# A change to a kernel

A Trainium2 kernel in raw Bass. Each change is traced through the code before it is run; then its result is given, and at the end why.

## The inputs

From the reference program:

~~~python
D_MODEL = 1024
BATCH = 1
SEQ = 128
DEPTH = 1
DEC_BATCH = 1
DEC_SEQ = 512
PAST_LEN = 128
GRID_W = 64
N_HEADS = 8
N_KV_HEADS = 2
GROUP = N_HEADS // N_KV_HEADS
HEAD_DIM = 64
ATTN_WIDTH = N_HEADS * HEAD_DIM
KV_WIDTH = N_KV_HEADS * HEAD_DIM
WINDOW = 128
BLOCK = 128
ROPE_THETA = 10000.0
AXIS_DIM = HEAD_DIM // 2
AXIS_FREQS = AXIS_DIM // 2
CONV_CH = D_MODEL - ATTN_WIDTH
CONV_K = 31
CONV_PAD = CONV_K // 2
IN_WIDTH = ATTN_WIDTH + 2 * KV_WIDTH + 2 * CONV_CH
MIX_WIDTH = ATTN_WIDTH + CONV_CH
N_KEYS = 128
N_EXPERTS = N_KEYS * N_KEYS
PEER_HEADS = 8
PEER_QDIM = 256
PEER_HALF = PEER_QDIM // 2
PEER_TOPK = 16
PEER_TOKEN_BLOCK = 128
EPS = 1e-6
kernel_name = "hybrid_dit_swa_conformer_peer_step"
_drawn_inputs = setup_inputs
def setup_inputs(seed: int = 0) -> dict:
    key = jax.random.key(seed)
    ks = jax.random.split(key, 24)
    f = jnp.float32
    n = lambda k, shape, s: jax.random.normal(k, shape, f) * s
    return {
        "x_prompt": n(ks[0], (BATCH, SEQ, D_MODEL), 1.0),
        "x_sample": n(ks[1], (DEC_BATCH, DEC_SEQ, D_MODEL), 1.0),
        "cache_k": n(ks[2], (DEC_BATCH, DEPTH, PAST_LEN, N_KV_HEADS, HEAD_DIM), 1.0),
        "cache_v": n(ks[3], (DEC_BATCH, DEPTH, PAST_LEN, N_KV_HEADS, HEAD_DIM), 1.0),
        "c": n(ks[4], (DEC_BATCH, D_MODEL), 1.0),
        "c_ctx": n(ks[5], (D_MODEL,), 1.0),
        "norm1": 1.0 + n(ks[6], (DEPTH, D_MODEL), 0.01),
        "norm2": 1.0 + n(ks[7], (DEPTH, D_MODEL), 0.01),
        "w_ada": n(ks[8], (DEPTH, D_MODEL, 6 * D_MODEL), 0.5 * D_MODEL ** -0.5),
        "b_ada": n(ks[9], (DEPTH, 6 * D_MODEL), 0.02),
        "w_in": n(ks[10], (DEPTH, D_MODEL, IN_WIDTH), D_MODEL ** -0.5),
        "w_out": n(ks[11], (DEPTH, MIX_WIDTH, D_MODEL), MIX_WIDTH ** -0.5),
        "q_norm": 1.0 + n(ks[12], (DEPTH, HEAD_DIM), 0.01),
        "k_norm": 1.0 + n(ks[13], (DEPTH, HEAD_DIM), 0.01),
        "attn_sink": n(ks[14], (DEPTH, N_HEADS), 0.5),
        "conv_dw": n(ks[15], (DEPTH, CONV_K, CONV_CH), CONV_K ** -0.5),
        "conv_dw_b": n(ks[16], (DEPTH, CONV_CH), 0.02),
        "conv_ln_g": 1.0 + n(ks[17], (DEPTH, CONV_CH), 0.01),
        "conv_ln_b": n(ks[18], (DEPTH, CONV_CH), 0.02),
        "conv_pw": n(ks[19], (DEPTH, CONV_CH, CONV_CH), CONV_CH ** -0.5),
        "peer_wq": n(ks[20], (DEPTH, D_MODEL, PEER_HEADS * PEER_QDIM), D_MODEL ** -0.5),
        "peer_keys": n(ks[21], (DEPTH, PEER_HEADS, 2, N_KEYS, PEER_HALF), PEER_HALF ** -0.5),
        "peer_u": n(ks[22], (DEPTH, N_EXPERTS, D_MODEL), D_MODEL ** -0.5),
        "peer_v": n(ks[23], (DEPTH, N_EXPERTS, D_MODEL), 1.0),
    }
def setup_inputs(seed=0):
    import zlib
    import numpy as np
    out = dict(_drawn_inputs(seed))
    spreads = {}
    factors = {'cache_k': 3.197,
     'cache_v': 11.356,
     'norm1': 5.718,
     'norm2': 11.131,
     'q_norm': 8.0,
     'k_norm': 5.518,
     'attn_sink': 8.0,
     'conv_dw_b': 4.348,
     'conv_ln_g': 36.58,
     'conv_ln_b': 17.754}
    for name, (base, spread) in spreads.items():
        noise = np.random.default_rng([zlib.crc32(name.encode()), seed]).standard_normal(out[name].shape)
        drawn = base * np.exp(spread * noise) if base else spread * noise
        out[name] = __import__('jax').numpy.asarray(drawn.astype(out[name].dtype))
    for name, factor in factors.items():
        out[name] = (out[name] * factor).astype(out[name].dtype)
    return out
~~~

## The kernel

This version passes the check below. Parts that the changes do not touch are left out, as marked.

~~~python
from contextlib import ExitStack
import concourse.bass as bass
from concourse import mybir
F32 = mybir.dt.float32
F32R = mybir.dt.float32r
BF16 = mybir.dt.bfloat16
U32 = mybir.dt.uint32
ACT = mybir.ActivationFunctionType
ALU = mybir.AluOpType
AX_X = mybir.AxisListType.X
P = 128
D = 1024
DC = D // P
T_L, T_P = 512, 128
N = T_L + T_P
TILES = N // P
# ... lines 17 to 19 left out
N_DENSE = TILES - N_GATHER
ND = N_DENSE * P
# ... lines 22 to 26 left out
NY = T_L + PAD + T_P
YP = T_L + PAD
# ... lines 29 to 38 left out
RING = 4
N_ADA1, N_IN, N_ADA2, N_PW, N_OUT, N_WQ, N_ADA3 = 16, 14, 24, 4, 8, 16, 8
S_ADA1, S_IN, S_PW, S_OUT, S_WQ, S_ADA3, S_END = 0, 16, 54, 58, 66, 82, 90
# ... lines 42 to 56 left out
M_SH1, M_SC1, M_G1, M_SH2, M_SC2, M_G2 = (8 * i for i in range(6))
# ... lines 58 to 65 left out
NG = ND // TG
QUAD = 4
def attention_units():
    units = []
    for t in (TP, *range(T_L // P)):
        if t == TP:
            spans, m0 = [(0, True, TP, 1)], 2
        elif t == 0:
            spans, m0 = [(0, True, 0, 2), (2, False, 0, 1)], 2
        elif t == T_L // P - 1:
# ... lines 76 to 83 left out
TAP_OPS = TAPS + 1
def build(nc, x_in, wblk, vecs, consts, kctx, vctx, keys, table, ublk, vtab, y_out, o_k, o_v):
    ctx = ExitStack()
    with ctx:
        def sb(name, shape, dt=F32):
            return ctx.enter_context(nc.sbuf_tensor(name, shape, dt))
        def sem(name):
            return ctx.enter_context(nc.semaphore(name))
        x = sb("x", [P, DC, N])
        vec = sb("vec", [P, V_END])
        con = sb("con", [P, C_END])
# ... lines 95 to 100 stand in the diff
        ef = sb("ef", [P, TILES, SLOTS])
        h2tok = sb("h2tok", [P, N_GATHER, D])
        bestf = sb("bestf", [P, TILES, 2, TOP])
        top = sb("top", [P, TILES, TOP])
        topi = sb("topi", [P, TILES, TOP], U32)
        topf = sb("topf", [P, TILES, TOP], BF16)
        den = sb("den", [P, TILES * PH])
        mx, nm, sd, rs, es, rd = (sb(n, [P, 3, 4]) for n in ("mx", "nm", "sd", "rs", "es", "rd"))
        ixr = sb("ixr", [P, 2, 8], U32)
        av, ge, cf = (sb(n, [P, GB]) for n in ("av", "ge", "cf"))
        eT = sb("eT", [P, ND], U32)
        e1T, e2T, gT = (sb(n, [P, ND]) for n in ("e1T", "e2T", "gT"))
        slab = sb("slab", [P, 38400])
        def view(c0, *shape):
            n = 1
            for k in shape:
                n *= k
            flat = slab[:, c0:c0 + n]
            names = "abcd"[:len(shape)]
            if len(shape) == 1:
                return flat
            return flat.rearrange(f"p ({' '.join(names)}) -> p {' '.join(names)}", **dict(zip(names, shape)))
        h = view(0, DC, N)
        ring = view(5120, RING, DC, P)
        keyT = view(9216, SB, P)
        lead = [view(5120 + 1024 * j, DC, P) for j in range(14)] + [view(21872 + 1024 * j, DC, P) for j in range(2)]
        z = view(11264, QK, N)
        GLW = PAD + T_L + PAD + T_P + PAD
        gl = view(14464, CC, GLW)
        y = view(17204, CC, NY)
        sm = (view(19824, 4, 512), view(21872, 4, 512), view(36352, 4, 512))
        diag = view(35328, 2, 4, P)
        pt = view(23920, 2, 4, 4, P)
        mix = view(28016, DC, N)
        vtok = view(33136, TILES, P)
        rb = view(33776, NY)
        rq = view(34432, N)
        kc = view(35072, P)
        vc = view(35200, P)
        zsq = view(28016, QK, N)
# ... lines 141 to 146 stand in the diff
        scr = view(25344, 2, TILES, P)
        hit = view(13824, TILES, CAND, TOP)
        place = view(22784, TILES * TOP * CAND // 2).bitcast(BF16).rearrange("p (t n k) -> p t n k", t=TILES, n=CAND)
        cand, cand2, eid = view(17824, TILES, CAND), view(18080, TILES, CAND), view(35456, TILES, CAND)
        hit_last = view(35712, N_GATHER, CAND, TOP)
        half, half_last = view(22784, TILES, TOP, CAND // 2), view(37312, N_GATHER, TOP, CAND // 2)
        ex = view(18608, TILES, PH, TOP)
        count = view(19248, CAND * TOP // 2).bitcast(BF16).rearrange("p (n k) -> p n k", n=CAND)
        accs = (view(9216, 2, D), view(23552, 2, D))
        e1u, e2u = (view(33792 + n, ND).bitcast(U32) for n in (0, ND))
        gnT, away = view(34560, ND), view(34944, 4, KEYS)
# ... lines 158 to 162 left out
        wgt = view(36864, 4, ND)
# ... lines 164 to 166 left out
        whi, uhi, vhi = split("whi", 0, [P, 2, ND]), split("uhi", 768, [P, 2, DC, P]), split("vhi", 3072, [P, 2, D])
        ulo, vlo, wlo = split("ulo", 5120, [P, 4, DC, P]), split("vlo", 19456, [P, 4, D]), split("wlo", 36864, [P, 4, ND])
        hhi, hlo = split("hhi", 27648, [P, DC, ND]), split("hlo", 30720, [P, DC, ND])
        g_dram = nc.dram_tensor("g_dram", [KEYS // QUAD, P, NG, QUAD * TG], F32).ap()
        psum = ctx.enter_context(nc.psum_tensor("psum", [P, 8, 512], F32))
        def bank(b, n=1):
            return psum[:, b:b + n, :].rearrange("p a n -> p (a n)")
        ld_vec = sem("ld_vec"); ld_x = sem("ld_x"); ld_con = sem("ld_con"); ld_sel = sem("ld_sel"); ld_key = sem("ld_key"); cond_zero = sem("cond_zero"); ones_set = sem("ones_set"); cond_set = sem("cond_set")
        mod_set = sem("mod_set"); row_copied = sem("row_copied"); ada_tp = sem("ada_tp"); blk_done = sem("blk_done")
        squares = sem("squares"); sums = sem("sums"); sums_read = sem("sums_read"); inverse = sem("inverse"); root = sem("root"); piled = sem("piled")
        scaled = sem("scaled"); h_ready = sem("h_ready"); lin_act = sem("lin_act"); lin_dve = sem("lin_dve"); spread = sem("spread")
        znorm = sem("znorm"); rd_set = sem("rd_set"); rot_done = sem("rot_done"); rot_read = sem("rot_read"); qk_ready = sem("qk_ready"); sc_done = sem("sc_done")
        sc_read = sem("sc_read"); mx_ready = sem("mx_ready"); ex_done = sem("ex_done"); p_ready = sem("p_ready"); tp_done = sem("tp_done")
# ... lines 180 to 186 stand in the diff
        g_made = sem("g_made"); g_first = sem("g_first"); g_laid = sem("g_laid"); hsplit = sem("hsplit"); uhi_set = sem("uhi_set"); ulo_set = sem("ulo_set")
        vhi_set = sem("vhi_set"); vlo_set = sem("vlo_set"); act_done = sem("act_done"); gel_set = sem("gel_set"); w_set = sem("w_set")
        whi_set = sem("whi_set"); wlo_set = sem("wlo_set"); out_done = sem("out_done"); row_used = sem("row_used")
        ix_copied = sem("ix_copied"); dots = sem("dots"); gelued = sem("gelued"); coef = sem("coef"); acc_set = sem("acc_set")
        summed = sem("summed"); evacuated = sem("evacuated"); fin_tp = sem("fin_tp"); fin_read = sem("fin_read"); stored = sem("stored")
        kv_stored = sem("kv_stored")
        lead_in = [sem(f"lead_in{i}") for i in range(N_ADA1)]
        ring_in = [sem(f"ring_in{i}") for i in range(RING)]
        u_in, v_in, g_in, g_out = ([sem(f"{n}{i}") for i in range(2)] for n in ("u_in", "v_in", "g_in", "g_out"))
        row_in = [sem(f"row_in{i}") for i in range(GR)]
        block = ctx.enter_context(nc.Block())
# ... lines 198 to 200 left out
        lin, stat = (bank(0, 2), bank(2, 2)), bank(4, 2)
# ... lines 202 to 211 left out
        def _(sp):
            def load(blk, n):
                def one(j, i=None):
                    at = blk + j
                    src = wblk[at] if i is None else wblk[bass.ds(i * RING + at, 1)].rearrange("a p c n -> (a p) c n")
                    sp.wait_ge(blk_done, at - RING + 1 if i is None else i * RING + (at - RING + 1))
                    sp.dma_start(ring[:, at % RING], src).then_inc(ring_in[at % RING], 16)
                whole = n // RING
                with sp.Fori(0, whole) as i:
                    for j in range(RING):
                        one(j, i)
                for j in range(whole * RING, n):
# ... lines 224 to 230 left out
            for j in range(RING):
                sp.wait_ge(blk_done, j + 1)
# ... lines 233 to 235 left out
            load(S_IN + RING, S_OUT - S_IN - RING)
# ... lines 237 to 245 left out
            def load_quad(q_, odd, last=False):
                sp.wait_ge(act_done, 4 * q_ - 2)
                u_pair(0, bass.ds(2 * q_, 1))
                sp.wait_ge(out_done, 4 * q_ - 2)
                v_pair(0, bass.ds(2 * q_, 1))
                sp.wait_ge(act_done, 4 * q_)
                u_pair(1, bass.ds(2 * q_ + 1, 1))
                if not last:
                    sp.wait_ge(w_set, 4 * q_)
                    weights_quad(1 - odd, bass.ds(q_ + 1, 1))
                sp.wait_ge(out_done, 4 * q_)
                v_pair(1, bass.ds(2 * q_ + 1, 1))
# ... lines 258 to 261 left out
            sp.wait_ge(blk_done, S_END)
# ... lines 263 to 267 left out
            sp.wait_ge(g_laid, ND // 4)
# ... lines 269 to 288 left out
        def _(pe):
            def weights(seq, i=None):
                if seq < N_ADA1:
                    pe.wait_ge(lead_in[seq], 16)
                    return lead[seq]
                n = 16 * ((seq - N_ADA1) // RING + 1)
                pe.wait_ge(ring_in[seq % RING], n if i is None else i * 16 + n)
                return ring[:, seq % RING]
            def ada(seq, b, j0=0, j1=ADA_G):
                for j in range(j0, j1):
                    w = weights(seq + j - j0)
# ... lines 300 to 302 left out
                    last.then_inc(blk_done, 1)
# ... lines 304 to 308 left out
            def both(dst, w, src, l0, p0, start, stop):
                pe.matmul(dst[:, 0:512], w, src[:, l0:l0 + T_L], start=start, stop=stop)
                return pe.matmul(dst[:, 512:N], w, src[:, p0:p0 + T_P], start=start, stop=stop)
            def column_sum(src, chunks, k):
                if k:
                    pe.wait_ge(sums_read, k)
                for c in range(chunks):
                    last = both(stat, ones[:], src[:, c, :], 0, T_L, c == 0, c == chunks - 1)
                last.then_inc(sums, 1)
            def linear(dst, w, src, chunks=DC, p0=T_L, fresh=None):
                for c in range(chunks):
                    if fresh is not None:
                        pe.wait_ge(h_ready, fresh + c + 1)
                    last = both(dst, w[:, c, :], src[:, c, :], 0, p0, c == 0, c == chunks - 1)
                last.then_inc(blk_done, 1)
# ... lines 324 to 327 left out
            for g in range(groups1):
                ada(S_ADA1 + ADA_G * g, g)
                if g == 0:
                    pe.wait_ge(squares, 1)
# ... lines 332 to 337 left out
            def spread_root(c):
                pe.wait_ge(sums_read, 2) if c < 1 else pe.wait_ge(znorm, c)
                both(stat, con[0:2 * QK, C_SPREAD + P * c:C_SPREAD + P * (c + 1)], rq[0:2 * QK, :], 0, T_L, True, True).then_inc(spread, 1)
            def rotate(c):
# ... lines 342 to 344 left out
                pe.matmul(psum[:, 6, :], con[:, C_ROT:C_ROT + P], z[:, c, 0:T_L], start=True, stop=True).then_inc(rot_done, 1)
            def root_sums():
                pe.wait_ge(ld_con, 48)
                pe.wait_ge(lin_act, B_QK + 1)
                pe.wait_ge(sums_read, 1)
                for c in range(QK):
                    last = both(stat[0:2 * QK], con[:, C_SUM + 10 * c:C_SUM + 10 * c + 10], zsq[:, c, :], 0, T_L, c == 0, c == QK - 1)
                last.then_inc(sums, 1)
            for b, (kind, _) in enumerate(IN_KINDS):
                if b >= 2:
                    pe.wait_ge(lin_act, b - 1)
                w = weights(in_block(b))
                if kind == "v":
                    for t in range(TILES):
                        for c in range(DC):
                            last = pe.matmul(lin[b % 2][:, t * P:(t + 1) * P], h[:, c, t * P:(t + 1) * P], w[:, c, :],
                                             start=(c == 0), stop=(c == DC - 1))
                    last.then_inc(blk_done, 1)
                elif b == B_LAST:
                    pe.wait_ge(root, 2)
                    spread_root(0)
                    pe.wait_ge(mod_set, N_MID)
                    for c in range(DC):
                        last = both(lin[b % 2], w[:, c, :], h[:, c, :], 0, T_L, c == 0, c == DC - 1)
                        if c == DC - 1:
                            last.then_inc(blk_done, 1)
# ... lines 371 to 373 left out
                else:
                    linear(lin[b % 2], w, h, fresh=None if b else 0)
# ... lines 376 to 427 left out
            def conv_sum(src):
                for c in range(CC):
                    pe.matmul(psum[:, 4, :], ones[:], src[:, c, 0:512], start=(c == 0), stop=(c == CC - 1))
                    last = pe.matmul(psum[:, 5, 0:NY - 512], ones[:], src[:, c, 512:NY], start=(c == 0), stop=(c == CC - 1))
                last.then_inc(sums, 1)
# ... lines 433 to 435 left out
            pe.wait_ge(lin_act, N_IN)
# ... lines 437 to 440 left out
            for un in range(N_UNITS):
# ... lines 442 to 448 left out
                if un == N_UNITS - 1:
                    pe.wait_ge(sums_read, 3)
                    pe.wait_ge(squares, 2)
# ... lines 452 to 456 left out
            pe.wait_ge(attn_ready, N_UNITS)
            for b in range(N_PW):
                if b >= 2:
                    pe.wait_ge(lin_act, N_IN + b - 1)
                linear(lin[b % 2], weights(S_PW + b), y, CC, YP)
            pe.wait_ge(lin_act, N_IN + N_PW)
            def out_blocks(i, first):
                for j in range(RING):
                    pe.wait_ge(lin_dve, max(j - 1, 0) + 1 if first else i * RING + j)
                    linear(lin[j % 2], weights(S_OUT + j, None if first else i), mix)
            pe.wait_ge(mod_set, 1 + N_MID)
# ... lines 468 to 478 stand in the diff
                if i is None:
                    if b >= 2:
                        pe.wait_ge(sk_read, b - 1)
                else:
                    pe.wait_ge(sk_read, i * RING + (b - 1))
                kt = keyT[:, b, :] if i is None else keyT[:, bass.ds(i * RING + b, 1), :].rearrange("p a n -> p (a n)")
                for k, t in enumerate(ORDER):
                    b0 = 4 + 2 * (b % 2) + k // 4
# ... lines 487 to 500 stand in the diff
            key_scores(SB - 1)
            for k in range(N_GATHER):
                t = ORDER[k]
                for half in range(2):
                    for c in range(4):
                        last = pe.transpose(psum[:, 2 * k + half, c * P:(c + 1) * P], h[:, 4 * half + c, t * P:(t + 1) * P], ident)
                    last.then_inc(h2_tp, 1)
            pe.wait_ge(sk_read, SB)
            for g in range(N_ADA3 // ADA_G):
                ada(S_ADA3 + ADA_G * g, 4 + g)
            pe.wait_ge(row_copied, groups1 + (N_ADA2 + N_ADA3) // ADA_G)
# ... lines 512 to 522 left out
            for b in range(ND // 4):
# ... lines 524 to 531 left out
                if b == ND // 8:
                    pe.wait_ge(slot_set, N_DENSE)
                    pe.wait_ge(hsplit, 2)
                    pe.wait_ge(ulo_set, 2)
                if b >= ND // 8:
                    n, c, k = early[b - ND // 8]
                    w, m = ((uhi[:, n], hhi), (uhi[:, n], hlo), (ulo[:, n], hhi))[k]
                    last = pe.matmul(psum[:, n, 0:ND], w[:, c, :], m[:, c, :], start=(c == 0 and k == 0), stop=(c == DC - 1 and k == 2))
                    if c == DC - 1 and k == 2:
                        last.then_inc(act_done, 1)
            def activations(n, jj):
# ... lines 543 to 547 left out
                for c in range(DC):
                    for w, m in ((uhi[:, b], hhi), (uhi[:, b], hlo), (ulo[:, jj % 4], hhi)):
                        last = pe.matmul(psum[:, b, 0:ND], w[:, c, :], m[:, c, :], start=(m_ == 0), stop=(m_ == 3 * DC - 1))
# ... lines 551 to 563 left out
            pe.wait_ge(g_laid, ND // 4)
# ... lines 565 to 586 left out
        def _(act):
            def add_shift(half, col):
                for c in range(DC):
                    act.wait_ge(scaled, DC * half + c + 1)
                    act.activation(h[:, c, 0:T_L], h[:, c, 0:T_L], ACT.Identity, bias=mod[:, col + c, 0:1])
                    act.activation(h[:, c, T_L:N], h[:, c, T_L:N], ACT.Identity, bias=mod[:, col + c, 1:2]).then_inc(h_ready, 1)
# ... lines 593 to 596 left out
            act.activation(h, x[:], ACT.Square).then_inc(squares, 1)
            def copy_rows(done, dst, b):
                act.wait_ge(blk_done, done)
                act.copy(dst, psum[:, b, :]).then_inc(row_copied, 1)
            groups1 = N_ADA1 // ADA_G
            for g in range(groups1):
                copy_rows(S_ADA1 + ADA_G * (g + 1), modrow[0][:, g], g)
                if g == groups1 - 2:
                    act.wait_ge(inverse, 1)
                    act.activation(rb[:, 0:N], rb[:, 0:N], ACT.Sqrt).then_inc(root, 1)
            add_shift(0, M_SH1)
            for b, (kind, c) in enumerate(IN_KINDS):
                act.wait_ge(blk_done, in_block(b) + 1)
                src = lin[b % 2][:, 0:N]
                if kind == "v":
                    act.copy(vtok.rearrange("p t n -> p (t n)"), src).then_inc(lin_act, 1)
                elif kind in "kq":
                    act.copy(z[:, c, :], src)
                    act.activation(zsq[:, c, :], src, ACT.Square).then_inc(lin_act, 1)
                else:
                    left, right, func = (ga, gap, ACT.Copy) if kind == "a" else (gg, ggp, ACT.Sigmoid)
                    act.activation(left[:, c, :], src[:, 0:T_L], func)
                    act.activation(right[:, c, :], src[:, T_L:N], func).then_inc(lin_act, 1)
# ... lines 620 to 622 left out
                elif b % 2 == 0 and g:
                    act.wait_ge(ada_tp, 1 + g)
                    for j in range(ADA_G):
                        col = M_G1 + ADA_G * (g - 1) + j
                        last = act.activation(mod[:, col, :], psum[:, 6 if g < N_MID else 7, 2 * j:2 * j + 2], ACT.Identity, bias=V(V_BADA + col))
                    last.then_inc(mod_set, 1)
                if b == B_QK:
                    act.wait_ge(inverse, 2)
                    act.activation(rq[0:2 * QK, :], rq[0:2 * QK, :], ACT.Sqrt).then_inc(root, 1)
            def exps(un):
                b, nk = un % 3, UNITS[un][4]
                act.wait_ge(mx_ready, un + 1)
                for j in range(4):
                    act.activation(sm[b][:, j, 0:nk * P], sm[b][:, j, 0:nk * P], ACT.Exp, bias=nm[:, b, j:j + 1], accum_out=rs[:, b, j:j + 1])
                act.activation(es[:, b, :], sd[:, b, :], ACT.Exp).then_inc(ex_done, 1)
            def lay(un):
# ... lines 639 to 641 left out
                for j in range(4):
                    k, at = 4 * un + j, 2 * (j % 2) + j // 2
                    act.wait_ge(tp_done, k + 1)
                    act.copy(pt[:, un % 2, 0:nk, at, :], psum[:, 2 * (k % 2), 0:nk * P].rearrange("p (k n) -> p k n", k=nk)).then_inc(tp_read, 1)
            def mixed(un):
                t, pair, _, _, _ = UNITS[un]
                act.wait_ge(pv_done, un + 1)
                act.copy(mix[:, 2 * pair:2 * pair + 2, t * P:(t + 1) * P],
                         psum[:, 1 + 2 * (un % 2), 0:2 * P].rearrange("p (h n) -> p h n", h=2)).then_inc(attn_ready, 1)
            exps(0)
            for un in range(N_UNITS):
                if un + 1 < N_UNITS:
                    exps(un + 1)
                else:
                    act.wait_ge(centred, CC)
                    act.activation(view(0, CC, NY), y, ACT.Square).then_inc(squares, 1)
# ... lines 658 to 660 left out
            act.wait_ge(inverse, 3)
            act.activation(rb, rb, ACT.Sqrt).then_inc(root, 1)
            mixed(N_UNITS - 1)
            for c in range(CC):
                act.wait_ge(yscaled, c + 1)
                act.activation(y[:, c, :], y[:, c, :], ACT.Silu, bias=V(V_LB + c), scale=V(V_LG + c)).then_inc(y_ready, 1)
            act.dma_start(o_k, z[:, 0, T_L:N]).then_inc(kv_stored, 16)
            act.dma_start(o_v, vtok[:, TP, :]).then_inc(kv_stored, 16)
            for b in range(N_PW):
                act.wait_ge(blk_done, S_PW + b + 1)
                act.copy(mix[:, QC + b, :], lin[b % 2][:, 0:N]).then_inc(lin_act, 1)
# ... lines 672 to 685 stand in the diff
                    act.copy(q[:, j, :], lin[j % 2][:, 0:N]).then_inc(lin_act, 1)
            queries(0, True)
            with act.Fori(1, N_WQ // RING) as i:
                queries(i, False)
            for k in range(N_GATHER):
                for half in range(2):
                    act.wait_ge(h2_tp, 2 * k + half + 1)
                    act.copy(h2tok[:, k, 512 * half:512 * (half + 1)], psum[:, 2 * k + half, :]).then_inc(h2_tok, 1)
            for g in range(N_ADA3 // ADA_G):
                copy_rows(S_ADA3 + ADA_G * (g + 1), modrow[2][:, g], 4 + g)
            def u_lead(n, jj, first=False):
                act.wait_ge(u_in[jj // 2 % 2], n * 4 - 4 * (jj % 4) + 16)
                if not (first and jj < 2):
                    act.wait_ge(act_done, n - 1)
                act.copy(uhi[:, jj % 2], uraw[:, jj // 2 % 2, jj % 2]).then_inc(uhi_set, 1)
            act.wait_ge(shifted, 1)
            act.activation(ex, ex, ACT.Exp).then_inc(exped, 1)
            act.wait_ge(hsplit, 2)
            for n in range(2):
                u_lead(n, n, True)
            for k in range(N_DENSE):
                t = ORDER[N_GATHER + k]
                act.wait_ge(by_slot, k + 1)
                act.copy(eT[:, t * P:(t + 1) * P], psum[:, k, 0:P]).then_inc(slot_number, 1)
                act.copy(gT[:, t * P:(t + 1) * P], psum[:, k, P:2 * P])
                act.activation(gnT[:, t * P:(t + 1) * P], psum[:, k, P:2 * P], ACT.Copy, scale=-1.0).then_inc(slot_set, 1)
            def distance(b):
# ... lines 713 to 715 left out
                act.activation(away[:, b % 4, :], con[:, C_IOTA:C_IOTA + KEYS], ACT.Abs, bias=e2T[:, col:col + 1], scale=-1.0).then_inc(away_set, 1)
            def hot_row(b):
# ... lines 718 to 721 left out
                act.activation(hot_b[:, b % 4, 3, :], away[:, b % 4, :], ACT.Relu, bias=gT[:, col:col + 1], scale=gnT[:, col:col + 1])\
# ... lines 723 to 728 left out
            for b in range(ND // 4):
                if b + 3 < ND // 4:
                    distance(b + 3)
                if b + 2 < ND // 4:
# ... lines 733 to 737 left out
                act.copy(gbuf[:, group % 2, :, 4 * m:4 * m + 4],
                         psum[:, 4 + b % 4, :].rearrange("p (t k) -> p k t", t=4)).then_inc(g_laid, 1)
            gwf = gw[:].rearrange("p t s -> p (t s)")
            def v_lead(n, jj, first=False):
                act.wait_ge(v_in[jj // 2 % 2], n * 4 - 4 * (jj % 4) + 16)
                if not (first and jj < 2):
                    act.wait_ge(out_done, n - 1)
                act.copy(vhi[:, jj % 2, :], vraw[:, jj // 2 % 2, jj % 2, :]).then_inc(vhi_set, 1)
            def gelu(n, jj):
                act.wait_ge(act_done, n + 1)
                act.activation(wgt[:, jj % 4, :], psum[:, jj % 2, 0:ND], ACT.Gelu).then_inc(gel_set, 1)
            def w_lead(n, jj):
                act.wait_ge(w_set, n + 1)
                act.copy(whi[:, jj % 2, :], wgt[:, jj % 4, :]).then_inc(whi_set, 1)
            def coefficients(n, jj, static=False):
                for e in range(2):
# ... lines 754 to 757 left out
                    g_col = slice(2 * n + e, 2 * n + e + 1) if static else bass.ds(2 * n + e, 1)
                    act.activation(cf[:, at:at + 1], gwf[:, g_col], ACT.Copy, scale=ge[:, at:at + 1]).then_inc(coef, 1)
# ... lines 760 to 784 left out
            for t in range(N_DENSE):
# ... lines 786 to 788 left out
                act.copy(final_src(k), bank(2 + 2 * ORDER[k], 2)).then_inc(evacuated, 1)
        @block.vector
        def _(v):
# ... lines 792 to 797 left out
            def read_mod(k, b, n, col):
                v.wait_ge(ada_tp, k)
                bias = V(V_BADA + col, n).unsqueeze(2).broadcast_to([P, n, 2])
                v.tensor_tensor(mod[:, col:col + n, :], psum[:, b, 0:2 * n].rearrange("p (c k) -> p c k", k=2), bias, ALU.add).then_inc(mod_set, 1)
                v.wait_ge(mod_set, k)
            def norm_gain(half, scale_col, norm_col):
                for k in range(2):
                    step(v.scalar_tensor_tensor(out=gain[:, half, k, :], in0=mod[:, scale_col:scale_col + DC, k], scalar=1.0,
                                                in1=V(norm_col, DC), op0=ALU.add, op1=ALU.mult))
                settle()
            def inverse_mean(k, r, src, width):
                v.wait_ge(sums, k)
                v.tensor_scalar(r, src, 1.0 / width, EPS, ALU.mult, ALU.add).then_inc(sums_read, 1)
                v.wait_ge(sums_read, k)
                v.reciprocal(r, r).then_inc(inverse, 1)
            def rms_scale(half, root_k):
                v.wait_ge(root, root_k)
                for c in range(DC):
                    v.scalar_tensor_tensor(out=h[:, c, 0:T_L], in0=x[:, c, 0:T_L], scalar=gain[:, half, 0, c:c + 1], in1=rb[:, 0:T_L],
                                           op0=ALU.mult, op1=ALU.mult)
                    v.scalar_tensor_tensor(out=h[:, c, T_L:N], in0=x[:, c, T_L:N], scalar=gain[:, half, 1, c:c + 1], in1=rb[:, T_L:N],
                                           op0=ALU.mult, op1=ALU.mult).then_inc(scaled, 1)
            def taps(c, k0, k1):
                for k in range(k0, k1):
                    src, dst = gl[:, c, k:k + NY], rb if k % 2 else y[:, c, :]
                    w = V(V_CW + TAPS * c + k)
                    if k == 0:
                        ins = v.tensor_scalar(dst, src, w, V(V_CB + c), ALU.mult, ALU.add)
                    elif k == 1:
                        v.wait_ge(conv_step, TAP_OPS * c)
                        ins = v.tensor_scalar(dst, src, w, None, ALU.mult)
                    else:
                        v.wait_ge(conv_step, TAP_OPS * c + k - 1)
                        ins = v.scalar_tensor_tensor(out=dst, in0=src, scalar=w, in1=dst, op0=ALU.mult, op1=ALU.add)
                    ins.then_inc(conv_step, 1)
                if k1 == TAPS:
                    v.wait_ge(conv_step, TAP_OPS * c + TAPS)
                    v.tensor_tensor(y[:, c, :], y[:, c, :], rb, ALU.add).then_inc(conv_step, 1)
            def gate(c, ready):
                v.wait_ge(lin_act, ready)
                step(v.tensor_tensor(gl[:, c, PAD:PAD + T_L], ga[:, c], gg[:, c], ALU.mult))
                step(v.tensor_tensor(gl[:, c, 2 * PAD + T_L:GLW - PAD], gap[:, c], ggp[:, c], ALU.mult))
                settle()
            v.sem_inc(lin_dve, 1)
            v.wait_ge(ld_vec, 16)
            v.wait_ge(ld_x, 16)
            inverse_mean(1, rb[:, 0:N], stat[:, 0:N], D)
# ... lines 845 to 848 left out
            step(v.memset(gl[:, :, PAD + T_L:2 * PAD + T_L], 0.0))
# ... lines 850 to 853 left out
            def unit_root(c):
                v.wait_ge(spread, c + 1)
                v.scalar_tensor_tensor(out=z[:, c, :], in0=z[:, c, :], scalar=V(V_QG if c else V_KG), in1=stat[:, 0:N],
                                       op0=ALU.mult, op1=ALU.mult).then_inc(znorm, 1)
            def place_turn(c):
# ... lines 859 to 861 left out
                step(v.tensor_tensor(rope[:, c % 2, 0, :], z[:, c, 0:T_L], con[:, C_COS:C_COS + T_L], ALU.mult))
                v.wait_ge(rot_done, c + 1)
                v.tensor_tensor(rope[:, c % 2, 1, :], psum[:, 6, :], con[:, C_SIN:C_SIN + T_L], ALU.mult).then_inc(rot_read, 1)
                settle()
                v.wait_ge(rot_read, c + 1)
                v.tensor_tensor(z[:, c, 0:T_L], rope[:, c % 2, 0, :], rope[:, c % 2, 1, :], ALU.add).then_inc(qk_ready, 1)
            inverse_mean(2, rq[0:2 * QK, :], stat[0:2 * QK, 0:N], HD)
# ... lines 869 to 874 left out
            def mask_and_max(un):
# ... lines 876 to 881 left out
                for j in range(4):
                    v.wait_ge(sc_done, 2 * un + j // 2 + 1)
                    v.tensor_tensor_reduce(out=sm[b][:, j, 0:w], in0=psum[:, 4 + j, 0:w], in1=con[:, C_MASK + m0 * P:C_MASK + m0 * P + w], scale=SCALE,
                                           scalar=sink[:, j:j + 1], op0=ALU.add, op1=ALU.max, accum_out=mx[:, b, j:j + 1]).then_inc(sc_read, 1)
                v.wait_ge(sc_read, 4 * un + 4)
                step(v.tensor_scalar(nm[:, b, :], mx[:, b, :], -1.0, None, ALU.mult))
                v.tensor_tensor(sd[:, b, :], sink, mx[:, b, :], ALU.subtract).then_inc(mx_ready, 1)
            def reciprocals(un):
# ... lines 890 to 897 left out
                v.tensor_tensor(diag[:, un % 2], ident.unsqueeze(1).broadcast_to([P, 4, P]), rd[:, b, :].unsqueeze(2).broadcast_to([P, 4, P]), ALU.mult)\
# ... lines 899 to 905 left out
            for un in range(N_UNITS):
# ... lines 907 to 910 left out
                if un == N_UNITS - 2:
                    v.wait_ge(sums, 3)
                    v.tensor_scalar(rb, stat[:, 0:NY], 1.0 / (CC * P), None, ALU.mult).then_inc(sums_read, 1)
                    v.wait_ge(sums_read, 3)
                    v.wait_ge(conv_step, CC * TAP_OPS)
                    for c in range(CC):
                        v.tensor_tensor(y[:, c, :], y[:, c, :], rb, ALU.subtract).then_inc(centred, 1)
                if un + 1 < N_UNITS:
                    reciprocals(un + 1)
            inverse_mean(4, rb, stat[:, 0:NY], CC * P)
            v.wait_ge(root, 3)
            v.wait_ge(centred, CC)
            for c in range(CC):
                v.tensor_tensor(y[:, c, :], y[:, c, :], rb, ALU.mult).then_inc(yscaled, 1)
            v.wait_ge(mod_set, 1 + N_MID)
            norm_gain(1, M_SC2, V_NORM2)
            for j in range(N_OUT):
                v.wait_ge(blk_done, S_OUT + j + 1)
                for k, (c0, c1) in enumerate(((0, T_L), (T_L, N))):
# ... lines 930 to 935 stand in the diff
                        v.wait_ge(piled, j - 2)
# ... lines 937 to 946 stand in the diff
                v.wait_ge(folded, i * TILES)
                v.tensor_reduce(ef[:, :, bass.ds((i - 1) * TOP, TOP)], half, AX_X, ALU.add).then_inc(looked, 1)
            def search(i, first):
                k = [0]
                def tk(ins):
                    k[0] += 1
                    return ins.then_inc(topk_step, 1)
                def own():
                    v.wait_ge(topk_step, i * HEAD_STEPS + (1 + k[0]))
                    hold()
                for s_ in range(2):
# ... lines 958 to 960 left out
                    if s_ == 0 and not first:
                        v.wait_ge(number_step, i * NUMBER_STEPS)
# ... lines 963 to 977 left out
                v.sem_inc(ranked, 1)
# ... lines 979 to 998 left out
                tk(v.tensor_tensor(ex[:, :, bass.ds(i, 1), :].rearrange("p t a k -> p t (a k)"), top[:],
                                   top[:, :, 0:1].broadcast_to([P, TILES, TOP]), ALU.subtract))
                own()
                if not first:
                    numbers(i)
                    v.wait_ge(valued, i * TILES)
# ... lines 1005 to 1016 left out
            def tried_numbers(k):
                t = N_GATHER + k
                v.tensor_tensor(hit[:, t], place[:, t], eid[:, t, :].unsqueeze(2).broadcast_to([P, CAND, TOP]), ALU.mult).then_inc(tried, 1)
# ... lines 1020 to 1023 left out
            def u_rest(n, jj):
                v.wait_ge(uhi_set, n + 1)
                v.tensor_tensor(ulo[:, jj % 4], uraw[:, jj // 2 % 2, jj % 2], uhi[:, jj % 2].bitcast(F32), ALU.subtract).then_inc(ulo_set, 1)
            exh = ex.rearrange("p t h k -> p (t h) k")
            v.wait_ge(found, PH)
            v.wait_ge(number_step, PH * NUMBER_STEPS)
# ... lines 1030 to 1038 left out
            v.tensor_tensor(gw[:].rearrange("p t (h k) -> p (t h) k", h=PH), exh, den[:].unsqueeze(2).broadcast_to([P, TILES * PH, TOP]), ALU.mult)\
# ... lines 1040 to 1044 left out
            for k in range(N_DENSE):
# ... lines 1046 to 1056 left out
                for b in range(k * P // 4, (k + 1) * P // 4):
                    if b >= 4:
                        v.wait_ge(g_made, b - 3)
                    for m in range(3):
                        col = token_of(b) + m
                        v.tensor_scalar(hot_b[:, b % 4, m, :], con[:, C_IOTA:C_IOTA + KEYS], e2T[:, col:col + 1], gT[:, col:col + 1],
                                        ALU.is_equal, ALU.mult)
# ... lines 1064 to 1067 left out
                if k == 0:
                    v.wait_ge(folded, TILES * (PH - 1) + N_GATHER)
# ... lines 1070 to 1078 left out
            def w_rest(n, jj):
                v.wait_ge(whi_set, n + 1)
                v.wait_ge(w_set, n + 1)
                v.tensor_tensor(wlo[:, jj % 4, :], wgt[:, jj % 4, :], whi[:, jj % 2, :].bitcast(F32), ALU.subtract).then_inc(wlo_set, 1)
            def v_rest(n, jj):
                v.wait_ge(vhi_set, n + 1)
                v.tensor_tensor(vlo[:, jj % 4, :], vraw[:, jj // 2 % 2, jj % 2, :], vhi[:, jj % 2, :].bitcast(F32), ALU.subtract).then_inc(vlo_set, 1)
            def weigh(n, jj):
# ... lines 1087 to 1090 left out
                v.tensor_tensor(wb, wb, gin[:, jj // QUAD, :, m * TG:(m + 1) * TG], ALU.mult).then_inc(w_set, 1)
            def dot(n, jj, k, e):
                sl = 2 * jj + e
                v.wait_ge(row_in[sl % GR], 8 * n - 8 * (jj % (GR // 2)) + 16)
                v.scalar_tensor_tensor(out=rows[:, sl % GR, 0:D], in0=rows[:, sl % GR, 0:D], scalar=1.0, in1=h2tok[:, k, :],
                                       op0=ALU.mult, op1=ALU.mult, accum_out=av[:, sl:sl + 1]).then_inc(dots, 1)
            def add_row(n, jj, k, e, first=False):
                sl = 2 * jj + e
                v.wait_ge(coef, 2 * n + (e + 1))
                if not first:
                    v.wait_ge(row_used, 2 * n + e)
                v.scalar_tensor_tensor(out=accs[k][:, e, :], in0=rows[:, sl % GR, D:2 * D], scalar=cf[:, sl:sl + 1], in1=accs[k][:, e, :],
                                       op0=ALU.mult, op1=ALU.add).then_inc(row_used, 1)
            def expert_step(i, k, first=False, last=False):
                for jj in range(JB):
                    n = i * JB + jj
                    v_rest(n, jj)
                    if not (last and jj == JB - 1 or first and jj == 0):
# ... lines 1109 to 1113 left out
                    for e in range(2):
                        add_row(n, jj, k, e, first and jj == 0 and e == 0)
# ... lines 1116 to 1126 left out
            for k in range(TILES):
                t = ORDER[k]
                for c in range(DC):
# ... lines 1130 to 1132 left out
                    v.scalar_tensor_tensor(out=xc, in0=psum[:, c // 4, (c % 4) * P:(c % 4 + 1) * P], scalar=mod[:, M_G2 + c, int(t == TP):int(t == TP) + 1],
                                           in1=xc, op0=ALU.mult, op1=ALU.add).then_inc(fin_read, 1)
        @block.gpsimd
        def _(pool):
            pool.memset(scond[:], 0.0).then_inc(cond_zero, 1)
            pool.memset(ones[:], 1.0).then_inc(ones_set, 1)
            def look_up(i, tiles, hit, half):
                pool.wait_ge(ranked, i + 1)
                pool.sem_inc(paced_pool, 1)
                pool.tensor_copy(bestf[:], besti).then_inc(number_step, 1)
                pool.wait_ge(number_step, i * NUMBER_STEPS + 1)
                pool.sem_inc(paced_pool, 1)
                pool.tensor_scalar(bestf[:, :, 0, :], bestf[:, :, 0, :], float(KEYS), None, ALU.mult).then_inc(number_step, 1)
                pool.wait_ge(number_step, i * NUMBER_STEPS + 2)
                at = 0
                for i0, rows_, w in RUNS:
                    shape = [P, TILES, rows_, w]
                    pool.tensor_tensor(eid[:, :, at:at + rows_ * w].rearrange("p h (r w) -> p h r w", r=rows_),
                                       bestf[:, :, 0, i0:i0 + rows_].unsqueeze(3).broadcast_to(shape),
                                       bestf[:, :, 1, 0:w].unsqueeze(2).broadcast_to(shape), ALU.add).then_inc(number_step, 1)
                    at += rows_ * w
                pool.wait_ge(number_step, (i + 1) * NUMBER_STEPS)
                pool.wait_ge(found, i + 1)
                for t in range(tiles):
# ... lines 1157 to 1162 stand in the diff
            idxf = idxu[:].rearrange("p t s -> p (t s)")
            def fetch_pair(n, jj, copies, static=False, wait=True):
                q_ = jj % JB
                half = q_ // 4
                if q_ % 4 == 0:
                    pool.tensor_copy(ixr[:, half, :], idxf[:, 2 * n:2 * n + 8] if static else idxf[:, bass.ds(2 * n, 8)]).then_inc(ix_copied, 1)
                    pool.wait_ge(ix_copied, copies)
                for e in range(2):
                    sl = 2 * q_ + e
                    if wait:
                        pool.wait_ge(row_used, 2 * n + (e + 1 - GR))
                    pool.sem_inc(paced_pool, 1)
                    pool.indirect_dma_start(out=rows[:, sl % GR, :], out_offset=None, in_=table,
                                            in_offset=bass.IndirectOffsetOnAxis(ap=ixr[:, half, sl % 8:sl % 8 + 1], axis=0)).then_inc(row_in[sl % GR], 16)
            pool.wait_ge(row_copied, (N_ADA1 + N_ADA2 + N_ADA3) // ADA_G)
            pool.wait_ge(ada_tp, 2 + N_MID)
            pool.wait_ge(hsplit, 2)
# ... lines 1180 to 1192 left out
            pool.wait_ge(g_made, ND // 4)
# ... lines 1194 to 1205 left out
def constants():
# ... lines 1207 to 1228 left out
    t = np.arange(T_L)
# ... lines 1230 to 1232 left out
    con[:, C_COS:C_COS + T_L] = np.cos(ang)
    con[:, C_SIN:C_SIN + T_L] = np.sin(ang)
    return con
def kernel(x_prompt, x_sample, cache_k, cache_v, c, c_ctx, norm1, norm2, w_ada, b_ada, w_in, w_out, q_norm, k_norm, attn_sink,
# ... lines 1237 to 1257 left out
    for b in range(N_IN):
# ... lines 1259 to 1302 left out
~~~

## The check

Each version is built for the chip and then run in the instruction-level simulator with its race detector on. The run must end, and the outputs must be finite and agree with the reference within bounds. A version can fail by a data race, a semaphore race, a deadlock, NaN or inf, wrong values, a read of memory that it has not written, or a refusal by the build. The simulator fills memory that was never written with NaN and refuses most reads of bytes that still belong to an earlier tile.

## Change 1, to the kernel above

~~~diff
--- before.py
+++ after.py
@@ -95,6 +95,7 @@
         ones = sb("ones", [P, P])
         mod = sb("mod", [P, 48, 2])
         gain = sb("gain", [P, 2, 2, DC])
+        qshift = sb("qshift", [P, 2, 2])
         scond = sb("scond", [P, DC, COLS])
         idxu = sb("idxu", [P, TILES, SLOTS], U32)
         gw = sb("gw", [P, TILES, SLOTS])
@@ -141,6 +142,7 @@
         ga, gg = view(19824, CC, 512), view(23920, CC, 512)
         gap, ggp = view(21872, CC, P), view(25968, CC, P)
         rope = view(28016, 2, 2, 512)
+        xg = view(13824, DC, N + 2)
         modrow = (view(19824, 4, ADA_G * P), view(22384, 2, ADA_G * P), view(9216, 2, ADA_G * P))
         q = view(11264, RING, N)
         best, besti = view(21504, TILES, 2, TOP), view(21664, TILES, 2, TOP).bitcast(U32)
@@ -180,7 +182,7 @@
         tp_read = sem("tp_read"); pv_done = sem("pv_done"); attn_ready = sem("attn_ready"); conv_step = sem("conv_step")
         centred = sem("centred"); yscaled = sem("yscaled"); y_ready = sem("y_ready"); sk_done = sem("sk_done"); sk_read = sem("sk_read")
         shifted = sem("shifted"); exped = sem("exped"); picked = sem("picked"); found = sem("found"); looked = sem("looked")
-        ranked = sem("ranked"); folded = sem("folded"); number_step = sem("number_step"); valued = sem("valued"); h2_tp = sem("h2_tp")
+        ranked = sem("ranked"); folded = sem("folded"); number_step = sem("number_step"); valued = sem("valued"); h2_tp = sem("h2_tp"); xg_ready = sem("xg_ready"); shift_laid = sem("shift_laid"); q_scaled = sem("q_scaled"); q_shift = sem("q_shift")
         h2_tok = sem("h2_tok"); dve_step = sem("dve_step"); topk_step = sem("topk_step"); paced = sem("paced")
         paced_pool = sem("paced_pool"); by_slot = sem("by_slot"); slot_number = sem("slot_number"); slot_set = sem("slot_set"); tried = sem("tried"); dense_looked = sem("dense_looked"); halves_set = sem("halves_set")
         hot_a_set = sem("hot_a_set"); hot_b_set = sem("hot_b_set"); hot_c_set = sem("hot_c_set"); away_set = sem("away_set")
@@ -468,11 +470,23 @@
             out_blocks(0, True)
             with pe.Fori(1, N_OUT // RING) as i:
                 out_blocks(i, False)
-            pe.wait_ge(piled, DC - 2)
-            both(stat, ones[:], h[:, 0, :], 0, T_L, True, False)
-            pe.wait_ge(squares, 2 + DC)
-            both(stat, ones[:], h[:, DC - 1, :], 0, T_L, False, True).then_inc(sums, 1)
-            pe.wait_ge(lin_dve, N_OUT + 1)
+            def early_queries(j):
+                pe.wait_ge(lin_dve, N_OUT + j)
+                w = weights(S_WQ + j)
+                for c in range(DC):
+                    if j == 0:
+                        pe.wait_ge(xg_ready, c + 1)
+                    pe.matmul(lin[j][:, 0:T_L], w[:, c, :], xg[:, c, 0:T_L], start=(c == 0), stop=(c == DC - 1))
+                    last = pe.matmul(lin[j][:, T_L:N + 2], w[:, c, :], xg[:, c, T_L:N + 2], start=(c == 0), stop=(c == DC - 1))
+                    if j == 0 and c == 3:
+                        pe.wait_ge(piled, DC - 2)
+                        both(stat, ones[:], h[:, 0, :], 0, T_L, True, False)
+                        pe.wait_ge(squares, 2 + DC)
+                        both(stat, ones[:], h[:, DC - 1, :], 0, T_L, False, True).then_inc(sums, 1)
+                last.then_inc(blk_done, 1)
+            pe.wait_ge(shift_laid, 1)
+            for j in range(2):
+                early_queries(j)
             def key_scores(b, i=None):
                 at = b % RING
                 pe.wait_ge(lin_act, N_IN + N_PW + b + 1 if i is None else i * RING + (N_IN + N_PW + b + 1))
@@ -487,14 +501,12 @@
                     last = pe.matmul(psum[:, b0, (k % 4) * P:(k % 4 + 1) * P], q[:, at, t * P:(t + 1) * P], kt, start=True, stop=True)
                 last.then_inc(sk_done, 1)
             def query_blocks(i, first):
-                for j in range(RING):
-                    pe.wait_ge(lin_act, N_IN + N_PW + max(j - 1, 0) if first else i * RING + (N_IN + N_PW + j - 1))
-                    linear(lin[j % 2], weights(S_WQ + j, None if first else i), h, fresh=DC if first and j == 0 else None)
-                    if first and j < 2:
-                        key_scores(j)
-                    elif not first or j > 2:
-                        key_scores(j - 1, None if first else i)
+                for j in range(2 if first else 0, RING):
+                    pe.wait_ge(lin_act, N_IN + N_PW + j - 1 if first else i * RING + (N_IN + N_PW + j - 1))
+                    linear(lin[j % 2], weights(S_WQ + j, None if first else i), h, fresh=DC if first and j == 2 else None)
+                    key_scores(j - 1, None if first else i)
             pe.wait_ge(ld_key, 16)
+            key_scores(0)
             query_blocks(0, True)
             with pe.Fori(1, N_WQ // RING) as i:
                 query_blocks(i, False)
@@ -672,14 +684,25 @@
             with act.Fori(0, N_OUT) as i:
                 act.wait_ge(lin_dve, i + 2)
                 act.activation(h[:, bass.ds(i, 1), :], x[:, bass.ds(i, 1), :], ACT.Square).then_inc(squares, 1)
+                act.activation(xg[:, bass.ds(i, 1), 0:T_L], x[:, bass.ds(i, 1), 0:T_L], ACT.Copy, scale=gain[:, 1, 0, bass.ds(i, 1)])
+                act.activation(xg[:, bass.ds(i, 1), T_L:N], x[:, bass.ds(i, 1), T_L:N], ACT.Copy, scale=gain[:, 1, 1, bass.ds(i, 1)]).then_inc(xg_ready, 1)
             act.wait_ge(inverse, 4)
             act.activation(rb[:, 0:N], rb[:, 0:N], ACT.Sqrt).then_inc(root, 1)
+            def finish_query(j):
+                act.wait_ge(blk_done, S_WQ + j + 1)
+                act.copy(qshift[:, j, :], lin[j][:, N:N + 2]).then_inc(q_shift, 1)
+                act.wait_ge(q_shift, j + 1)
+                act.wait_ge(q_scaled, j + 1)
+                act.activation(q[:, j, 0:T_L], q[:, j, 0:T_L], ACT.Identity, bias=qshift[:, j, 0:1])
+                act.activation(q[:, j, T_L:N], q[:, j, T_L:N], ACT.Identity, bias=qshift[:, j, 1:2]).then_inc(lin_act, 1)
+            finish_query(0)
             add_shift(1, M_SH2)
+            finish_query(1)
             act.wait_ge(kv_stored, 32)
             act.wait_ge(h_ready, 2 * DC)
             act.copy(hhi[:], h[:, :, 0:ND]).then_inc(hsplit, 1)
             def queries(i, first):
-                for j in range(RING):
+                for j in range(2 if first else 0, RING):
                     act.wait_ge(blk_done, S_WQ + j + 1 if first else i * RING + (S_WQ + j + 1))
                     if not first:
                         act.wait_ge(sk_done, i * RING + (j + 1 - RING))
@@ -930,6 +953,8 @@
                     last = v.scalar_tensor_tensor(out=x[:, j, c0:c1], in0=lin[j % 2][:, c0:c1], scalar=mod[:, M_G1 + j, k:k + 1], in1=x[:, j, c0:c1],
                                                   op0=ALU.mult, op1=ALU.add)
                 last.then_inc(lin_dve, 1)
+                if j == 0:
+                    v.tensor_copy(xg[:, :, N:N + 2], mod[:, M_SH2:M_SH2 + DC, :]).then_inc(shift_laid, 1)
                 if j >= 2:
                     v.wait_ge(squares, 2 + j)
                     if j >= 3:
@@ -937,10 +962,13 @@
                     v.tensor_tensor(h[:, 0, :], h[:, 0, :], h[:, j - 1, :], ALU.add).then_inc(piled, 1)
             v.wait_ge(lin_dve, N_OUT + 1)
             inverse_mean(5, rb[:, 0:N], stat[:, 0:N], D)
+            def scale_query(j):
+                v.wait_ge(blk_done, S_WQ + j + 1)
+                v.tensor_tensor(q[:, j, :], lin[j][:, 0:N], rb[:, 0:N], ALU.mult).then_inc(q_scaled, 1)
+            v.wait_ge(root, 4)
+            scale_query(0)
             rms_scale(1, 4)
-            v.wait_ge(scaled, 2 * DC)
-            v.wait_ge(hsplit, 1)
-            v.tensor_tensor(hlo[:], h[:, :, 0:ND], hhi[:].bitcast(F32), ALU.subtract).then_inc(hsplit, 1)
+            scale_query(1)
             def hold():
                 v.sem_inc(paced, 1)
             def numbers(i):
@@ -1157,6 +1185,8 @@
                     pool.tensor_tensor(hit[:, t], place[:, t], eid[:, t, :].unsqueeze(2).broadcast_to([P, CAND, TOP]), ALU.mult).then_inc(valued, 1)
                     pool.wait_ge(valued, i * TILES + (t + 1))
                     pool.tensor_tensor(half[:, t].rearrange("p k n -> p n k"), hit[:, t, 0:CAND // 2], hit[:, t, CAND // 2:CAND], ALU.add).then_inc(folded, 1)
+            pool.wait_ge(hsplit, 1)
+            pool.tensor_tensor(hlo[:], h[:, :, 0:ND], hhi[:].bitcast(F32), ALU.subtract).then_inc(hsplit, 1)
             with pool.Fori(0, PH - 1) as i:
                 look_up(i, TILES, hit, half)
             look_up(PH - 1, N_GATHER, hit_last, half_last)
~~~

### Trace

1. Hunks in order.
 - `qshift` is added: [P,2,2] F32.
 - `xg = view(13824, DC, N + 2)` is added: 8*642 = 5136 columns, 13824 to 18960.
 - Four semaphores are added: `xg_ready`, `shift_laid`, `q_scaled`, `q_shift`.
 - PE: the stat matmuls (banks 4, 5) move inside `early_queries`, which writes `lin[0]` (banks 0, 1) and `lin[1]` (banks 2, 3).
 - PE: `query_blocks` starts at j=2 on its first trip, and `key_scores(0)` comes before it.
 - ACT: the Fori also writes `xg`. `finish_query(0)` and `finish_query(1)` come before the wait on `kv_stored`, and `queries` starts at 2.
 - DVE: `shift_laid` copy and `scale_query(0/1)` are added, and the `hlo` subtraction is removed with its waits on `scaled` 16 and `hsplit` 1.
 - Pool: the `hlo` subtraction is added behind `hsplit` 1.

2. Does `xg` land on live bytes? `z` is 11264 to 14464, `gl` 14464 to 17204 and `y` 17204 to 19824, so `xg` covers z chunk 4, all of `gl` and part of `y`. The last reader of `y` is the PE's pointwise projection. ACT waits `blk_done` S_PW+4 before its Fori. DVE waits `blk_done` S_OUT+1 before its `xg[:, :, N:N+2]` copy. `gl` was read by the taps, before `centred`, on which ACT has waited. The area is free.

3. Are all `xg` columns written before the PE reads them? `pe.wait_ge(shift_laid, 1)` covers columns 640 to 641 of all eight chunks, and `xg_ready` c+1 covers columns 0 to 639 of chunk c. ACT executes Fori trips 0 to 7 in order, and the increment sits on the second `xg` activation of each. For j=1 all eight have been waited for. `gain[:, 1, ...]` is settled by DVE before the `lin_dve` increments on which ACT waits. The copy's `mod` shift columns lie among the middle groups (M_G1 = 16 up to 40) covered by `mod_set` 1+N_MID.

4. PSUM reuse by the early queries. `lin_dve` starts at 1. For j=0 the wait is for 8, so output blocks 0 to 6 have been read, and block 6 is the last user of `lin[0]`. For j=1 the wait is for 9, and block 7 freed `lin[1]`. The second matmul writes columns 512 to 641, 130 columns inside one bank. The stat group opened at c==3 is in banks 4 and 5, so its `start` clears nothing of the query groups.

5. Can the moved stat matmuls deadlock? At c==3 the PE needs `piled` 6 and `squares` 10. `squares` 10 is Fori trip 7, which needs `lin_dve` 9, from output block 7, already multiplied. `piled` 6 comes from DVE at j=7. Neither depends on later PE work. `blk_done` S_WQ+1 follows, then `sums`, `inverse` 4, `root` 4, `q_scaled` 1 and `lin_act` +1. `key_scores(0)` then overwrites banks 4 and 5 after DVE has read them. No cycle shows.

6. `query_blocks` counts. First trip, j=2: wait `lin_act` +1, given by `finish_query(0)`, so `lin[0]` has been read by both engines. `key_scores(1)` needs +2, from `finish_query(1)`; j=3 needs +2; then `key_scores(2)` needs +3. Trip i=1, j=0: wait +3, then `key_scores(-1, i)` reads slot 3, as before. Sixteen query increments of `lin_act` still result. This closes.

7. Arithmetic: DVE forms q = rb * W^T(x*gain), then ACT adds W^T shift per partition, with column 0 for tokens 0 to 511 and column 1 for the rest. `rb` is the inverse root after `root` 4. This equals projecting the modulated `h`.

8. Who else uses the bytes of `q[:, 0, :]`? `q = view(11264, RING, N)`, so q[:,0] is columns 11264 to 11903. `z[:, 0, :]` is the same columns. ACT issues `act.dma_start(o_k, z[:, 0, T_L:N]).then_inc(kv_stored, 16)`, which reads 11776 to 11903. Which wait keeps a writer of q[:,0] behind that DMA? Formerly the writer was ACT in `queries(0, True)`, after its own `act.wait_ge(kv_stored, 32)`.

9. The new first writer is DVE: `v.tensor_tensor(q[:, j, :], lin[j][:, 0:N], rb[:, 0:N], ALU.mult)`. Its waits are `blk_done` S_WQ+1 and `root` 4, with `sums` and `inverse` behind them. `root` 4 comes from ACT, but ACT has only issued the DMA by then; it waits for `kv_stored` after `finish_query(1)`. The Trainium skill's DMA page gives completion only through the full semaphore count, so issuing order proves nothing about the read. The DVE loop from `norm_gain` to `scale_query(0)` is printed and names no `kv_stored`. The left-out SP lines could hold such a wait, but no printed line shows one. On the printed lines the DMA read and the DVE write of 11776 to 11903 are unordered.

10. Do `finish_query` and `scale_query` touch one bank together? ACT's `act.copy(qshift[:, j, :], lin[j][:, N:N + 2])` reads columns 640 to 641, in bank 1 for j=0. Its wait is `blk_done` S_WQ+1, after the square root. DVE's `scale_query(0)` reads columns 0 to 639, banks 0 and 1, after `blk_done` S_WQ+1 and `root` 4. ACT waits on `q_scaled` only after its copy, and DVE never waits on `q_shift`. The two reads have no order. For j=1 both follow `scaled` 16 and meet in bank 3. The Trainium skill's PSUM page states that a ScalarE read with a VectorE read on one bank and quadrant raises the collision error, disjoint columns included.

11. `hlo` on Pool: `hlo` is 30720 to 33792, overlapping `rb` (33776 onward) by 16 columns and `vtok`. Could Pool overwrite `rb` while `scale_query(1)` reads it? Pool waits `hsplit` 1, which ACT raises after `finish_query(1)` (`q_scaled` 2) and after `kv_stored` 32. Both overlaps are closed. Its operands are all in SBUF, legal for Pool.

12. Weighing: counts, values and space hold. Two unordered pairs remain: the `o_k` DMA read against DVE's write of `q[:, 0, :]`, which lost its `kv_stored` guard, and the ACT and DVE reads of bank 1 and of bank 3. Both are met around `scale_query(0)`, before any output is compared. The forecast is a report from the race detector; the residual doubt is an unseen `kv_stored` wait and the treatment of two reads of a bank.

Verdict before the run: it fails with a data race (chance of passing: 7 in 100).

### Result

The version failed with a data race.

~~~text
PsumBankConflict: PSUM bank conflict (core 0): DVE READ(psum) and the earlier Activation READ(psum) both use PSUM bank 1, partitions 0-31, and nothing orders them: the earlier instruction is Activation instruction #219 and engine DVE is only synchronized with Activation instructions through #218.
Prior Instruction I-4051 : ACT TensorCopy wait:S[blk_done]>=67 out=[dt.float32@qshift_set:[[4, 128], [1, 2]]] in=[dt.float32@psum_set+640:[[4096, 128], [1, 2]]]  update:S[q_shift]++1
Current Instruction I-5971 : DVE TensorTensor wait:S[blk_done]>=67 out=[dt.float32@slab_set+11264:[[38400, 128], [1, 640]]] in=[dt.float32@psum_set:[[4096, 128], [1, 640]], dt.float32@slab_set+33776:[[38400, 128], [1, 640]]] op=AluOpType.mult  update:S[q_scaled]++1
~~~

## Trying a fix

Step 10 found this pair: I-4051 is ACT's `qshift` copy from column 640, I-5971 DVE's `scale_query(0)`, both in bank 1. Waiting on `q_shift` closes both banks. Step 9's lost `kv_stored` guard is restored before `scale_query(0)`.

~~~diff
--- before.py
+++ after.py
@@ -964,7 +964,9 @@
             inverse_mean(5, rb[:, 0:N], stat[:, 0:N], D)
             def scale_query(j):
+                v.wait_ge(q_shift, j + 1)
                 v.wait_ge(blk_done, S_WQ + j + 1)
                 v.tensor_tensor(q[:, j, :], lin[j][:, 0:N], rb[:, 0:N], ALU.mult).then_inc(q_scaled, 1)
             v.wait_ge(root, 4)
+            v.wait_ge(kv_stored, 32)
             scale_query(0)
             rms_scale(1, 4)
~~~

DVE now reads `lin[j]` after ACT's two-column copy and writes `q[:, 0, :]` after both stores. ACT raises `q_shift` before it waits on `q_scaled`, and its second copy needs only `add_shift`, fed by the earlier `rms_scale`, so no cycle forms. No count or space changes. The first stop hid the later phases: a rounding change in the reordered projection could flip a top-k choice, and left-out lines could meet the moved `hlo` work. Chance of passing: 83 in 100.

The patched version passed the check.

The run confirms that both waits together pass the check; the patched version was not run on a chip. The patch cures the bank fault. DVE gives up overlap with ACT's copies and both stores, and no run tested the `kv_stored` wait alone. The forecast's "needs only `add_shift`" is false: the second copy also waits for `blk_done` S_WQ+2 and, in ACT's program order, follows the wait for `q_scaled` 1.

## Why change 1 failed

The rule, from the message and the Trainium skill's PSUM page, is that two engines on one bank and quadrant need an order, reads against reads included, even at disjoint columns. Before the change ACT's `queries` was the one printed reader of a query block in `lin`, so no second reader had to be ordered against it.

A chip would be harmed when the two reads overlap: the same page measures a ScalarE read with a VectorE read raising `PSUM_COLLISION` (status 1004), mostly with wrong data for the readers. Nothing keeps the two apart, but ACT's copy reads two columns and DVE reads the 512 columns of bank 0 first, so whether they would meet in bank 1 is open (not run).

The trace in hindsight. The trace's forecast of a data race was right, and step 10 decided it. Recounted, one statement is false: step 5 lets `blk_done` S_WQ+1 come before `sums`, but the PE raises `sums` on the stat matmul at c==3 and `blk_done` only after c==7. The absence of a cycle does not depend on it.

Steps 8 and 9 add a second fault that the message does not name: DVE's write of `q[:, 0, :]` over slab columns 11776 to 11903, which the `o_k` DMA may still be reading. The patched version lacks it, since DVE itself waits for `kv_stored` 32 before `scale_query(0)`. Whether the detector would have reported it is not known. Step 9 left a doubt over unprinted SP lines, which the results do not settle. Step 12's doubt about two reads of a bank is settled: the checker objects.

To carry over. When a change lets two of TensorE, ScalarE and VectorE access one PSUM bank and quadrant, two reads included, check by bank and quadrant, not by column, that something orders the two accesses. When the first writer of reused bytes moves to another engine, check that it still inherits the wait for the DMA reading them.
